# A change to a kernel

A Trainium2 kernel in Tile for eight cores. Each change is traced through the code before it is run; then its result is given, and at the end why.

## The inputs

From the reference program:

~~~python
D_MODEL = 1024
BATCH = 1
SEQ = 1024
DEPTH = 1
MIX_WIDTH = D_MODEL
POOL_WIDTH = MIX_WIDTH // 2
POOL_WINDOWS = (2, 4, 8, 16)
N_POOL_GROUPS = len(POOL_WINDOWS)
POOL_GROUP_WIDTH = POOL_WIDTH // N_POOL_GROUPS
ATTN_WIDTH = MIX_WIDTH - POOL_WIDTH
HEAD_DIM = 64
N_HEADS = ATTN_WIDTH // HEAD_DIM
IN_WIDTH = POOL_WIDTH + 3 * ATTN_WIDTH + N_HEADS
D_FF = 4 * D_MODEL
BLOCK_Q = 128
LN_EPS = 1e-5
NEG_INF = -1e30
ALPHA = float((2.0 * DEPTH) ** 0.25)
BETA = float((8.0 * DEPTH) ** -0.25)
kernel_name = "hybrid_pool_fox_postnorm_trunk"
_drawn_inputs = setup_float32
def setup_float32(seed: int = 0) -> dict:
    key = jax.random.key(0)
    ks = jax.random.split(key, 12)
    f32 = jnp.float32
    x = jax.random.normal(ks[0], (BATCH, SEQ, D_MODEL), f32)
    w_in = jax.random.normal(ks[1], (DEPTH, D_MODEL, IN_WIDTH), f32) * D_MODEL ** -0.5
    col_scale = np.ones((IN_WIDTH,), np.float32)
    col_scale[:POOL_WIDTH] = BETA
    col_scale[POOL_WIDTH + 2 * ATTN_WIDTH:POOL_WIDTH + 3 * ATTN_WIDTH] = BETA
    w_in = w_in * jnp.asarray(col_scale)
    b_f = 3.0 + 0.5 * jax.random.normal(ks[2], (DEPTH, N_HEADS), f32)
    pool_w = jax.random.normal(ks[3], (DEPTH, N_POOL_GROUPS, POOL_GROUP_WIDTH, POOL_GROUP_WIDTH), f32) * POOL_GROUP_WIDTH ** -0.5
    pool_scale = 1.0 + 0.1 * jax.random.normal(ks[4], (DEPTH, POOL_WIDTH), f32)
    w_out = jax.random.normal(ks[5], (DEPTH, MIX_WIDTH, D_MODEL), f32) * (MIX_WIDTH ** -0.5 * BETA)
    ln1_g = 1.0 + 0.05 * jax.random.normal(ks[6], (DEPTH, D_MODEL), f32)
    ln1_b = 0.02 * jax.random.normal(ks[7], (DEPTH, D_MODEL), f32)
    w_mlp1 = jax.random.normal(ks[8], (DEPTH, D_MODEL, D_FF), f32) * D_MODEL ** -0.5
    w_mlp2 = jax.random.normal(ks[9], (DEPTH, D_FF, D_MODEL), f32) * (D_FF ** -0.5 * BETA)
    ln2_g = 1.0 + 0.05 * jax.random.normal(ks[10], (DEPTH, D_MODEL), f32)
    ln2_b = 0.02 * jax.random.normal(ks[11], (DEPTH, D_MODEL), f32)
    return {"x": x, "w_in": w_in, "b_f": b_f, "pool_w": pool_w, "pool_scale": pool_scale,
            "w_out": w_out, "ln1_g": ln1_g, "ln1_b": ln1_b, "w_mlp1": w_mlp1,
            "w_mlp2": w_mlp2, "ln2_g": ln2_g, "ln2_b": ln2_b}
def setup_float32(seed=0):
    import zlib
    import numpy as np
    out = dict(_drawn_inputs(seed))
    spreads = {}
    factors = {'b_f': 32.216, 'pool_scale': 3.062, 'ln1_b': 2.752, 'ln2_b': 2.835}
    for name, (base, spread) in spreads.items():
        noise = np.random.default_rng([zlib.crc32(name.encode()), seed]).standard_normal(out[name].shape)
        drawn = base * np.exp(spread * noise) if base else spread * noise
        out[name] = __import__('jax').numpy.asarray(drawn.astype(out[name].dtype))
    for name, factor in factors.items():
        out[name] = (out[name] * factor).astype(out[name].dtype)
    return out
def setup_inputs():
    return {k: jnp.asarray(v).astype(jnp.bfloat16) for k, v in setup_float32(0).items()}
~~~

## The kernel

This version passes the check below.

~~~python
import concourse.bass as bass
import concourse.tile as tile
from concourse import mybir
ACT = mybir.ActivationFunctionType
ALU = mybir.AluOpType
AX = mybir.AxisListType
BF = mybir.dt.bfloat16
F32 = mybir.dt.float32
I32 = mybir.dt.int32
GROUP = [list(range(8))]
ALPHA = float(2.0 ** 0.25)
EPS = 1e-5
NEG = -1e30
ALL = ("core_a", "core_b", "hbm")
NC = 4
def input_shard_spec():
    return {
        "b_f": (None, ALL),
        "pool_w": (None, ("core_a", "core_b"), None, "hbm"),
        "pool_scale": (None, ALL),
        "w_out": (None, None, ALL),
        "ln1_g": (None, ALL),
        "ln1_b": (None, ALL),
        "w_mlp1": (None, None, ALL),
        "w_mlp2": (None, ALL, None),
    }
def kernel(tc, ins, outs):
    nc = tc.nc
    ds = bass.ds
    x = ins["x"][0]
    w_in, w_out = ins["w_in"][0], ins["w_out"][0]
    b_f, pool_w, pool_scale = ins["b_f"][0], ins["pool_w"][0], ins["pool_scale"][0]
    g1, b1, g2, b2 = (ins[k][0] for k in ("ln1_g", "ln1_b", "ln2_g", "ln2_b"))
    w1, w2 = ins["w_mlp1"][0], ins["w_mlp2"][0]
    out = outs[0][0]
    from contextlib import ExitStack
    es = ExitStack()
    sb = es.enter_context(tc.tile_pool(name="sb", bufs=1))
    pp = es.enter_context(tc.tile_pool(name="pp", bufs=2, space=bass.MemoryType.PSUM))
    nc.scalar.preload_act_table_set("natural_log_exp_and_others")
    E = mybir.EngineType
    es.enter_context(tc.manual_schedule(engines={E.PE, E.DVE, E.Activation, E.Pool}))
    wz = sb.tile([128, 512], BF, name="wz")
    nc.vector.memset(wz[:], 0.0)
    ident = sb.tile([128, 128], BF, name="ident")
    nc.gpsimd.memset(ident[:], 1.0)
    nc.gpsimd.affine_select(out=ident[:], in_=ident[:], compare_op=ALU.is_equal, fill=0.0, base=0, pattern=[[-1, 128]], channel_multiplier=1)
    xs = [sb.tile([128, 1024], BF, name=f"xs{i}") for i in range(8)]
    wqk = sb.tile([128, 8, 128], BF, name="wqk")
    wvf = sb.tile([128, 8, 65], BF, name="wvf")
    wu = sb.tile([128, 8, 128], BF, name="wu")
    pw = sb.tile([128, 64], BF, name="pw")
    bf_t = sb.tile([128, 1], BF, name="bf_t")
    cols = sb.tile([128, 3], BF, name="cols")
    wo = sb.tile([128, 8, 128], BF, name="wo")
    w1s = sb.tile([128, 8, 512], BF, name="w1s")
    w2s = sb.tile([128, 4, 1024], BF, name="w2s")
    gb2 = sb.tile([4, 2, 256], BF, name="gb2")
    win_v = w_in.rearrange("(c p) n -> p c n", p=128)
    vpid = nc.vector.partition_id()
    wtab = sb.tile([128, 4, 3], F32, name="wtab")
    for g in range(4):
        wn = 2 << g
        for i, val in enumerate((float(wn), 1.0 / wn, float(wn - 128))):
            nc.vector.memset(wtab[:, g, i:i + 1], val)
    wsel = sb.tile([128, 3], F32, name="wsel")
    nc.vector.tensor_copy(wsel[:].unsqueeze(1), wtab[:, ds(vpid // 2, 1), :])
    def ldx(i):
        nc.sync.dma_start(xs[i][:], x[128 * i:128 * i + 128, :])
    ldx(0)
    nc.sync.dma_start(bf_t[:], b_f.unsqueeze(0).to_broadcast([128, 1]))
    ldx(1)
    pid = nc.sync.partition_id()
    nc.sync.dma_start(wvf[:, :, 0:64], win_v[:, :, ds(pid * 64 + 1536, 64)])
    nc.sync.dma_start(wvf[:, :, 64:65], win_v[:, :, ds(pid + 2048, 1)])
    ldx(2)
    ldx(3)
    nc.sync.dma_start(wqk[:, :, 0:64], win_v[:, :, ds(pid * 64 + 512, 64)])
    nc.sync.dma_start(wqk[:, :, 64:128], win_v[:, :, ds(pid * 64 + 1024, 64)])
    ldx(4)
    ldx(5)
    nc.sync.dma_start(wu[:], win_v[:, :, ds((pid // 2) * 128, 128)])
    nc.sync.dma_start(pw[:], pool_w[0])
    ldx(6)
    ldx(7)
    nc.sync.dma_start(cols[0:64, 0:1], pool_scale.unsqueeze(1))
    nc.sync.dma_start(cols[:, 1:2], g1.unsqueeze(1))
    nc.sync.dma_start(cols[:, 2:3], b1.unsqueeze(1))
    nc.sync.dma_start(wo[0:64], w_out[0:512, :].rearrange("(h p) n -> p h n", p=64))
    nc.sync.dma_start(wo[64:128], w_out[512:1024, :].rearrange("(h p) n -> p h n", p=64))
    nc.sync.dma_start(w1s[:], w1.rearrange("(c p) n -> p c n", p=128))
    nc.sync.dma_start(w2s[:], w2.rearrange("(c p) n -> p c n", p=128))
    nc.sync.dma_start(gb2[:, 0, :], g2.rearrange("(b c) -> b c", b=4))
    nc.sync.dma_start(gb2[:, 1, :], b2.rearrange("(b c) -> b c", b=4))
    def psT(dt=BF):
        return pp.tile([128, 1024 if dt == BF else 512], dt, name="T")
    qT = sb.tile([128, 1024], BF, name="qT")
    kT = sb.tile([128, 1024], BF, name="kT")
    R = sb.tile([128, 8, 2, 64], BF, name="R")
    U = sb.tile([128, 8, 64], BF, name="U")
    tri = sb.tile([128, 128], F32, name="tri")
    onesf = sb.tile([128, 128], F32, name="onesf")
    mask12 = sb.tile([12, 4], BF, name="mask12")
    mneg = sb.tile([128, 128], BF, name="mneg")
    mnegT = sb.tile([128, 128], BF, name="mnegT")
    D0 = sb.tile([128, 128], BF, name="D0")
    D0f = sb.tile([128, 128], BF, name="D0f")
    D1 = sb.tile([128, 128], BF, name="D1")
    colf = sb.tile([128, 3], F32, name="colf")
    ssel = sb.tile([128, 2, 2], BF, name="ssel")
    csel = sb.tile([32, 2, 128], BF, name="csel")
    grpo = sb.tile([128, 128], F32, name="grpo")
    sel4 = sb.tile([4, 32, 4], BF, name="sel4")
    eps_t = sb.tile([128, 1], F32, name="eps_t")
    g_ = nc.gpsimd
    dif_i = sb.tile([128, 128], I32, name="dif_i")
    g_.iota(dif_i[:], pattern=[[1, 128]], base=0, channel_multiplier=-1)
    cnt_i = sb.tile([128, 128], I32, name="cnt_i")
    g_.iota(cnt_i[:], pattern=[[1, 128]], base=1, channel_multiplier=0)
    g_.memset(R[:, :, 0, :], 1.0)
    g_.memset(tri[:], 1.0)
    g_.affine_select(out=tri[:], in_=tri[:], compare_op=ALU.is_ge, fill=0.0, base=0, pattern=[[1, 128]], channel_multiplier=-1)
    g_.memset(onesf[:], 1.0)
    g_.memset(kT[64:96, :], 0.0)
    g_.memset(kT[96:97, :], 1.0)
    g_.memset(qT[64:96, :], 1.0)
    g_.memset(mneg[:], 0.0)
    g_.affine_select(out=mneg[:], in_=mneg[:], compare_op=ALU.is_ge, fill=NEG, base=0, pattern=[[-1, 128]], channel_multiplier=1)
    g_.memset(mnegT[:], 0.0)
    g_.affine_select(out=mnegT[:], in_=mnegT[:], compare_op=ALU.is_ge, fill=NEG, base=0, pattern=[[1, 128]], channel_multiplier=-1)
    g_.memset(ssel[:], 0.0)
    g_.memset(ssel[:, 0, 0:1], 1.0)
    g_.memset(ssel[:, 1, 1:2], 1.0)
    g_.memset(csel[:], 1.0 / 1024)
    g_.memset(eps_t[:], EPS)
    g_.memset(grpo[:], 0.25)
    gv = grpo[:].rearrange("p (x b) -> p x b", b=4)
    g_.affine_select(out=gv, in_=gv, compare_op=ALU.is_ge, fill=0.0, base=0, pattern=[[-4, 32], [0, 4]], channel_multiplier=1)
    g_.affine_select(out=gv, in_=gv, compare_op=ALU.is_ge, fill=0.0, base=3, pattern=[[4, 32], [0, 4]], channel_multiplier=-1)
    nc.vector.tensor_tensor(mask12[:], ident[0:12, 0:4], ident[0:12, 4:8], ALU.add)
    nc.vector.tensor_tensor(mask12[:], mask12[:], ident[0:12, 8:12], ALU.add)
    nc.vector.tensor_copy(sel4[:], ident[0:4, 0:4].unsqueeze(1).to_broadcast([4, 32, 4]))
    dif = sb.tile([128, 128], F32, name="dif")
    nc.gpsimd.tensor_copy(dif[:], dif_i[:])
    cnt = sb.tile([128, 128], F32, name="cnt")
    nc.gpsimd.tensor_copy(cnt[:], cnt_i[:])
    dt_ = sb.tile([128, 128], F32, name="dt_")
    dt2 = sb.tile([128, 128], F32, name="dt2")
    for p in range(2):
        par = ident[0:32, 0:32].rearrange("q (r p a) -> q p r a", p=2, a=2)[:, p]
        red = sb.tile([32, 1], F32, name=f"par{p}")
        nc.vector.tensor_reduce(red[:], par, AX.XY, ALU.add)
        g_.tensor_scalar(csel[:, p, :], csel[:, p, :], red[:], None, ALU.mult)
    def const_b():
        g_.tensor_scalar(cnt[:], cnt[:], wsel[:, 0:1], None, ALU.min)
        g_.tensor_scalar(dt_[:], dif[:], wsel[:, 0:1], None, ALU.is_lt)
        g_.tensor_scalar(D1[:], dif[:], wsel[:, 2:3], wsel[:, 1:2], ALU.is_lt, ALU.mult)
        g_.tensor_scalar(dif[:], dif[:], 0.0, None, ALU.is_ge)
        g_.tensor_tensor(dt_[:], dif[:], dt_[:], ALU.mult)
        g_.tensor_scalar(dif[:], dt_[:], wsel[:, 1:2], None, ALU.mult)
        g_.tensor_tensor(D0[:], dif[:], ident[:], ALU.subtract)
        nc.scalar.activation(cnt[:], cnt[:], ACT.Ln)
        nc.scalar.activation(cnt[:], cnt[:], ACT.Exp, scale=-1.0)
        g_.tensor_tensor(dt2[:], dt_[:], cnt[:], ALU.mult)
        g_.tensor_tensor(D0f[:], dt2[:], ident[:], ALU.subtract)
    def const_c():
        nc.vector.tensor_copy(colf[0:64, 0:1], cols[0:64, 0:1])
        nc.vector.tensor_copy(colf[:, 1:3], cols[:, 1:3])
    xT = sb.tile([128, 8, 1024], BF, name="xT")
    bff = sb.tile([128, 1], F32, name="bff")
    nc.scalar.copy(bff[:], bf_t[:])
    fcol = sb.tile([128, 8], F32, name="fcol")
    inc = sb.tile([128, 8], F32, name="inc")
    def tr(s):
        pT = psT()
        for c in range(8):
            nc.tensor.transpose(pT[:, 128 * c:128 * c + 128], xs[s][:, 128 * c:128 * c + 128], ident[:])
        trs[s] = pT
    trs = {}
    def trc(s, eng):
        src = trs[s][:].rearrange("p (c r) -> p c r", c=8)
        dst = xT[:, :, 128 * s:128 * s + 128]
        if eng:
            nc.scalar.copy(dst, src)
        else:
            nc.vector.tensor_copy(dst, src)
    def vf(s):
        pr = pp.tile([128, 65], F32, name="O")
        for c in range(8):
            nc.tensor.matmul(pr[:], lhsT=xT[:, c, 128 * s:128 * s + 128], rhs=wvf[:, c, :], start=(c == 0), stop=(c == 7))
        nc.scalar.activation(fcol[:, s:s + 1], pr[:, 64:65], ACT.Identity, bias=bff[:])
        nc.scalar.copy(R[:, s, 1, :], pr[:, 0:64])
    pqs = {}
    def qk_half(n, part):
        cs = slice(512 * n, 512 * n + 512)
        if part == 0:
            pqs[n] = pp.tile([128, 512], F32, name="M")
        pq = pqs[n]
        for c in range(4 * part, 4 * part + 4):
            nc.tensor.matmul(pq[:], lhsT=wqk[:, c, :], rhs=xT[:, c, cs], start=(c == 0), stop=(c == 7))
    def qk_copy(n):
        cs = slice(512 * n, 512 * n + 512)
        pq = pqs[n]
        nc.scalar.mul(qT[0:64, cs], pq[0:64, :], 0.125)
        nc.scalar.copy(kT[0:64, cs], pq[64:128, :])
    gst = {}
    def gate_a(n):
        hs = slice(4 * n, 4 * n + 4)
        f = fcol[:, hs]
        a = sb.tile([128, 4], F32, name=f"a{n}")
        nc.vector.scalar_tensor_tensor(a[:], f, -1.0, f, ALU.mult, ALU.max)
        e = sb.tile([128, 4], F32, name=f"e{n}")
        nc.scalar.activation(e[:], a[:], ACT.Exp, scale=-1.0)
        nc.scalar.activation(e[:], e[:], ACT.Ln, bias=1.0)
        gst[n] = e
    def gate_a2(n):
        hs = slice(4 * n, 4 * n + 4)
        f = fcol[:, hs]
        e = gst[n]
        ls = sb.tile([128, 4], F32, name=f"ls{n}")
        nc.vector.scalar_tensor_tensor(ls[:], f, 0.0, e[:], ALU.min, ALU.subtract)
        init = inc[:, 3:4] if n else 0.0
        nc.vector.tensor_tensor_scan(inc[:, hs], ls[:], ls[:], init, ALU.add, ALU.bypass)
        pref = sb.tile([128, 4], F32, name=f"pref{n}")
        nc.vector.tensor_tensor(pref[:], inc[:, hs], ls[:], ALU.subtract)
        gst[n] = (ls, pref)
    def gate_b(n):
        ls, pref = gst[n]
        pcf = pp.tile([128, 4], F32, name="O")
        nc.tensor.matmul(pcf[:], lhsT=tri[:], rhs=ls[:], start=True, stop=False)
        nc.tensor.matmul(pcf[:], lhsT=onesf[:], rhs=pref[:], start=False, stop=True)
        ncf = sb.tile([128, 4], F32, name=f"ncf{n}")
        nc.vector.tensor_scalar(ncf[:], pcf[:], -1.0, None, ALU.mult)
        c3 = sb.tile([128, 12], BF, name=f"c3{n}")
        r3 = sb.tile([128, 4], F32, name=f"r3{n}")
        nc.vector.tensor_copy(c3[:, 0:4], ncf[:])
        nc.vector.tensor_tensor(r3[:], ncf[:], c3[:, 0:4], ALU.subtract)
        nc.vector.tensor_copy(c3[:, 4:8], r3[:])
        nc.vector.tensor_tensor(c3[:, 8:12], r3[:], c3[:, 4:8], ALU.subtract)
        gst[n] = c3
    def gate_c(n):
        c3 = gst[n]
        pc3 = pp.tile([12, 128], BF, name="O")
        nc.tensor.transpose(pc3[:], c3[:], ident[:])
        nc.vector.tensor_tensor(
            kT[64:76, 512 * n:512 * n + 512].rearrange("p (b j) -> p b j", b=4),
            pc3[:].unsqueeze(1).to_broadcast([12, 4, 128]),
            mask12[:].unsqueeze(2).to_broadcast([12, 4, 128]),
            ALU.mult,
        )
    wuT = sb.tile([128, 1024], BF, name="wuT")
    wcu = sb.tile([128, 8, 64], BF, name="wcu")
    def pool_w_t():
        pT = psT()
        for c in range(8):
            nc.tensor.transpose(pT[:, 128 * c:128 * c + 128], wu[:, c, :], ident[:])
        nc.vector.tensor_copy(wuT[:], pT[:])
    def pool_w_m():
        pc = pp.tile([128, 8, 64], F32, name="M")
        for c in range(8):
            nc.tensor.matmul(pc[:, c, :], lhsT=wuT[:, 128 * c:128 * c + 128], rhs=pw[:], start=(c == 0), stop=(c == 7), skip_group_check=True)
        nc.scalar.copy(wcu[:], pc[:])
    def pool_proj(half):
        pu = pp.tile([128, 4, 64], F32, name="O")
        for i in range(4):
            s = 4 * half + i
            for c in range(8):
                nc.tensor.matmul(pu[:, i, :], lhsT=xT[:, c, 128 * s:128 * s + 128], rhs=wcu[:, c, :], start=(i == 0 and c == 0), stop=(i == 3 and c == 7), skip_group_check=True)
        nc.scalar.copy(U[:, 4 * half:4 * half + 4, :], pu[:])
    NSEM = 5 * NC
    mixT = [sb.tile([128, 256], BF, name=f"mixT{c}") for c in range(NC)]
    mixG = [sb.tile([128, 8, 256], BF, name=f"mixG{c}") for c in range(NC)]
    stS = [sb.tile([2, 2, 256], BF, name=f"stS{c}") for c in range(NC)]
    stG = [sb.tile([32, 256], BF, name=f"stG{c}") for c in range(NC)]
    x1S = [sb.tile([128, 256], BF, name=f"x1S{c}") for c in range(NC)]
    x1G = [sb.tile([128, 8, 256], BF, name=f"x1G{c}") for c in range(NC)]
    part = [[sb.tile([128, 1024], BF, name=f"xs{2 * c + j}") for j in range(2)] for c in range(NC)]
    zr = [sb.tile([128, 8, 256], BF, name=f"zr{c}") for c in range(NC)]
    oS = [sb.tile([128, 256], BF, name=f"oS{c}") for c in range(NC)]
    oG = [sb.tile([128, 8, 256], BF, name=f"oG{c}") for c in range(NC)]
    shared = mixG + stG + x1G + zr + oG
    xTs = sb.tile([128, 1024], BF, name="xTs")
    gbB = sb.tile([128, 2, 256], F32, name="gbB")
    with tc.collective(replica_groups=GROUP, shared_outs=[t[:] for t in shared], sems=NSEM) as cc:
        sems = [cc.sems[5 * c:5 * c + 5] for c in range(NC)]
        nmx, pts = {}, {}
        def s_blk(b):
            qs = slice(128 * b, 128 * b + 128)
            nk = 128 * (b + 1)
            nms = []
            for n0 in range(0, nk, 512):
                n1 = min(n0 + 512, nk)
                last = n1 == nk
                pS = pp.tile([128, 512], F32, name="T" if b >= 4 and n0 else "S")
                nc.tensor.matmul(pS[:, 0:n1 - n0], lhsT=qT[0:76, qs], rhs=kT[0:76, n0:n1], start=True, stop=not last)
                if last:
                    nc.tensor.matmul(pS[:, nk - 128 - n0:nk - n0], lhsT=ident[:], rhs=mneg[:], start=False, stop=True)
                nm = sb.tile([128, 1], F32 if nk > 512 else BF, name=f"nm{b}_{n0}")
                nc.vector.tensor_reduce(nm[:], pS[:, 0:n1 - n0], AX.X, ALU.max, negate=True)
                nms.append(nm)
            if len(nms) == 2:
                nm = sb.tile([128, 1], BF, name=f"nmc{b}")
                nc.vector.tensor_tensor(nm[:], nms[0][:], nms[1][:], ALU.min)
            nmx[b] = nm
        def nm_row(c):
            q0 = 256 * c
            pm = pp.tile([1, 256], F32, name="O")
            for j in range(2):
                nc.tensor.matmul(pm[:, 128 * j:128 * j + 128], lhsT=nmx[2 * c + j][:], rhs=ident[:], start=(j == 0), stop=(j == 1), skip_group_check=True)
            nc.scalar.copy(qT[96:97, q0:q0 + 256], pm[:])
        def st(c, k2):
            q0 = 256 * c
            nkb = 2 * c + 2
            if k2 == 0:
                pts[c] = sb.tile([128, 8, 256], BF, name="PT", bufs=2)
            PT = pts[c]
            pST = pp.tile([128, 2, 256], F32, name="S")
            for kb in (k2, k2 + 1):
                sl = slice(128 * kb, 128 * kb + 128)
                lastk = kb == nkb - 1
                qq = slice(q0 + 128, q0 + 256) if lastk else slice(q0, q0 + 256)
                dst = pST[:, 1, 0:128] if lastk else pST[:, kb - k2, :]
                nc.tensor.matmul(dst, lhsT=kT[0:97, sl], rhs=qT[0:97, qq], start=(kb == k2), stop=(kb == k2 + 1 and k2 + 2 < nkb), skip_group_check=True)
            if k2 + 2 == nkb:
                nc.tensor.matmul(pST[:, 0, 0:128], lhsT=ident[:], rhs=mnegT[:], start=False, stop=False, skip_group_check=True)
                nc.tensor.matmul(pST[:, 1, 0:128], lhsT=ident[:], rhs=mnegT[:], start=False, stop=True, skip_group_check=True)
                w = 384
            else:
                w = 512
            nc.scalar.activation(PT[:, k2:k2 + 2, :].rearrange("p a b -> p (a b)")[:, 0:w], pST[:].rearrange("p a b -> p (a b)")[:, 0:w], ACT.Exp)
        def pv(c):
            PT = pts[c]
            nkb = 2 * c + 2
            pO = pp.tile([128, 256], F32, name="O")
            for kb in range(nkb):
                lhsT = R[:, kb, :, :].rearrange("p a b -> p (a b)")
                if kb < nkb - 1:
                    nc.tensor.matmul(pO[:], lhsT=lhsT, rhs=PT[:, kb, :], start=(kb == 0), stop=False, skip_group_check=True)
                else:
                    nc.tensor.matmul(pO[:, 128:256], lhsT=lhsT, rhs=PT[:, kb, 0:128], start=False, stop=True, skip_group_check=True)
            rec = sb.tile([128, 256], F32, name="rec", bufs=4)
            nc.scalar.activation(rec[64:128, :], pO[0:64, :], ACT.Ln)
            nc.scalar.activation(rec[64:128, :], rec[64:128, :], ACT.Exp, scale=-1.0)
            pos[c] = (pO, rec)
        pos = {}
        def pv2(c):
            pO, rec = pos[c]
            nc.vector.tensor_tensor(mixT[c][64:128, :], pO[64:128, :], rec[64:128, :], ALU.mult)
        def pool_mix(c):
            pY = pp.tile([64, 256], F32, name="O")
            for j in range(2):
                b = 2 * c + j
                o_ = pY[:, 128 * j:128 * j + 128]
                nc.tensor.matmul(o_, lhsT=U[:, b, :], rhs=(D0f if b == 0 else D0)[:], start=(j == 0), stop=False, skip_group_check=True)
                if b:
                    nc.tensor.matmul(o_, lhsT=U[:, b - 1, :], rhs=D1[:], start=False, stop=(j == 1), skip_group_check=True)
            nc.vector.tensor_scalar(mixT[c][0:64, :], pY[:], colf[0:64, 0:1], None, ALU.mult)
        def send_mix(c):
            i = cc.remote_dma_broadcast_einops(mixG[c][:], mixT[c][:], remote_sem=sems[c][0], repeat="R p f -> S p R f")
            cc.wait_inc(sems[c][0], i, acquire=[mixG[c][:]])
        ys = {}
        def w_stage(c):
            pW = pp.tile([128, 256], F32, name="M")
            for h in range(8):
                nc.tensor.matmul(pW[:], lhsT=wo[:, h, :], rhs=mixG[c][:, h, :], start=(h == 0), stop=(h == 7))
            y = sb.tile([128, 256], F32, name="y", bufs=4)
            nc.vector.scalar_tensor_tensor(y[:], xTs[:, 256 * c:256 * c + 256], ALPHA, pW[:], ALU.mult, ALU.add)
            yb = sb.tile([128, 256], BF, name="yb", bufs=4)
            nc.vector.tensor_copy(yb[:], y[:])
            yq = sb.tile([128, 256], BF, name="yq", bufs=4)
            nc.scalar.activation(yq[:], y[:], ACT.Square)
            ys[c] = (y, yb, yq)
        def w_stat(c):
            y, yb, yq = ys[c]
            ps = pp.tile([2, 256], F32, name="M")
            nc.tensor.matmul(ps[:], lhsT=ssel[:, 0, :], rhs=yb[:], start=True, stop=False)
            nc.tensor.matmul(ps[:], lhsT=ssel[:, 1, :], rhs=yq[:], start=False, stop=True)
            nc.vector.tensor_copy(stS[c][:, 0, :], ps[:])
            nc.vector.tensor_tensor(stS[c][:, 1, :], ps[:], stS[c][:, 0, :], ALU.subtract)
            i = cc.remote_dma_broadcast_einops(stG[c][:], stS[c][:], remote_sem=sems[c][1], repeat="R p a f -> S (R p a) f")
            cc.wait_inc(sems[c][1], i, acquire=[stG[c][:]])
        def ln1_stage(c):
            y = ys[c][0]
            pm0 = pp.tile([128, 256], F32, name="M")
            nc.tensor.matmul(pm0[:], lhsT=csel[:, 0, :], rhs=stG[c][:], start=True, stop=True)
            pm1 = pp.tile([128, 256], F32, name="M")
            nc.tensor.matmul(pm1[:], lhsT=csel[:, 1, :], rhs=stG[c][:], start=True, stop=True)
            mu2 = sb.tile([128, 256], F32, name="mu2", bufs=2)
            nc.scalar.activation(mu2[:], pm0[:], ACT.Square)
            t = sb.tile([128, 256], F32, name="t", bufs=4)
            nc.vector.tensor_tensor(t[:], y[:], pm0[:], ALU.subtract)
            var = sb.tile([128, 256], F32, name="var", bufs=4)
            nc.vector.tensor_tensor(var[:], pm1[:], mu2[:], ALU.subtract)
            nc.vector.tensor_scalar(var[:], var[:], 0.0, None, ALU.max)
            nc.scalar.activation(var[:], var[:], ACT.Ln, bias=eps_t[:])
            nc.scalar.activation(var[:], var[:], ACT.Exp, scale=-0.5)
            l1[c] = (t, var)
        l1 = {}
        def ln1_b(c):
            t, var = l1[c]
            nc.vector.tensor_tensor(t[:], t[:], var[:], ALU.mult)
            nc.vector.tensor_scalar(x1S[c][:], t[:], colf[:, 1:2], colf[:, 2:3], ALU.mult, ALU.add)
            i = cc.remote_dma_broadcast_einops(x1G[c][:], x1S[c][:], remote_sem=sems[c][2], repeat="R p f -> S p R f")
            cc.wait_inc(sems[c][2], i, acquire=[x1G[c][:]])
        xrow = {}
        def resid(c):
            pT = pp.tile([128, 2, 128], BF, name="T")
            xr = sb.tile([128, 2, 128], BF, name="xr", bufs=4)
            for j in range(2):
                nc.tensor.transpose(pT[:, j, :], x1S[c][:, 128 * j:128 * j + 128], ident[:])
            nc.scalar.mul(xr[:], pT[:], ALPHA)
            xrow[c] = xr
        hts = {}
        def mlp1(c, f2):
            if f2 == 0:
                hts[c] = sb.tile([128, 4, 256], BF, name="hT", bufs=2)
            hT = hts[c]
            pH = pp.tile([128, 2, 256], F32, name="S")
            for i in range(2):
                f = 2 * f2 + i
                for k in range(8):
                    nc.tensor.matmul(pH[:, i, :], lhsT=w1s[:, k, 128 * f:128 * f + 128], rhs=x1G[c][:, k, :], start=(i == 0 and k == 0), stop=(i == 1 and k == 7), skip_group_check=True)
            rl = sb.tile([128, 2, 256], BF, name="rl", bufs=2)
            nc.scalar.activation(rl[:], pH[:], ACT.Relu)
            rls[c, f2] = rl
        rls = {}
        def sq(c, f2):
            rl, hT = rls[c, f2], hts[c]
            nc.vector.tensor_tensor(hT[:, 2 * f2:2 * f2 + 2, :], rl[:], rl[:], ALU.mult)
        def mlp2(c, j):
            hT = hts[c]
            for n in range(2):
                pz = pp.tile([128, 512], F32, name="T")
                for f in range(4):
                    nc.tensor.matmul(pz[:], lhsT=hT[:, f, 128 * j:128 * j + 128], rhs=w2s[:, f, 512 * n:512 * n + 512], start=(f == 0), stop=(f == 3))
                if n:
                    nc.scalar.copy(part[c][j][:, 512:1024], pz[:])
                else:
                    nc.vector.tensor_copy(part[c][j][:, 0:512], pz[:])
            pd = part[c][j][:].rearrange("p (s q) -> p s q", s=8)[:, ds(vpid, 1), :]
            nc.vector.tensor_tensor(pd, pd, xrow[c][:, j:j + 1, :], ALU.add)
            rs_tot[c] = rs_tot.get(c, 0) + cc.remote_dma_broadcast_einops(
                zr[c][64 * j:64 * j + 64, :, :], part[c][j][:].rearrange("p (b q) -> p b q", b=4), remote_sem=sems[c][3],
                rearrange="R (S a) b c -> S (a b) R c")
            if j:
                cc.wait_inc(sems[c][3], rs_tot[c], acquire=[zr[c][:]])
        rs_tot = {}
        def mlp(c):
            mlp1(c, 0)
            mlp1(c, 1)
            mlp2(c, 0)
            mlp2(c, 1)
        l2 = {}
        def ln2_a(c):
            pz = pp.tile([128, 256], F32, name="O")
            for r in range(8):
                nc.tensor.matmul(pz[:], lhsT=ident[:], rhs=zr[c][:, r, :], start=(r == 0), stop=(r == 7))
            st = sb.tile([128, 6], F32, name="st", bufs=2)
            nc.vector.bn_stats(st[:], pz[:])
            mv = sb.tile([128, 2], F32, name="mv", bufs=2)
            l2[c] = (pz, mv)
            nc.vector.bn_aggr(mv[:], st[:])
            nc.vector.scalar_tensor_tensor(mv[:, 1:2], mv[:, 0:1], mv[:, 0:1], mv[:, 1:2], ALU.mult, ALU.add)
        def ln2_b(c):
            pz, mv = l2[c]
            pg = pp.tile([128, 2], F32, name="O")
            nc.tensor.matmul(pg[:], lhsT=grpo[:], rhs=mv[:], start=True, stop=True)
            mg = sb.tile([128, 2], F32, name="mg", bufs=2)
            nc.vector.tensor_copy(mg[:], pg[:])
            m2 = sb.tile([128, 1], F32, name="m2", bufs=2)
            nc.vector.tensor_tensor(m2[:], mg[:, 0:1], mg[:, 0:1], ALU.mult)
            nc.vector.tensor_scalar(m2[:], mg[:, 1:2], m2[:], 0.0, ALU.subtract, ALU.max)
            nc.scalar.activation(m2[:], m2[:], ACT.Ln, bias=eps_t[:])
            nc.scalar.activation(m2[:], m2[:], ACT.Exp, scale=-0.5)
            o1 = sb.tile([128, 256], F32, name="o1", bufs=2)
            nc.vector.scalar_tensor_tensor(o1[:], pz[:], mg[:, 0:1], gbB[:, 0, :], ALU.subtract, ALU.mult)
            l2[c] = (o1, m2)
        def ln2_c(c):
            o1, m2 = l2[c]
            nc.vector.scalar_tensor_tensor(oS[c][:], o1[:], m2[:], gbB[:, 1, :], ALU.mult, ALU.add)
            i = cc.remote_dma_broadcast_einops(oG[c][:], oS[c][:], remote_sem=sems[c][4], repeat="R p f -> S p R f")
            cc.wait_inc(sems[c][4], i, acquire=[oG[c][:]])
            for j in range(2):
                r0 = 256 * c + 128 * j
                dst = out[r0:r0 + 128, :].rearrange("(S a) (b q) -> (a b) S q", S=8, b=4)
                nc.sync.dma_start(dst, oG[c][64 * j:64 * j + 64, :, :])
        pw0 = pp.tile([128, 512], F32, name="S")
        for i in range(7):
            nc.tensor.matmul(pw0[:], lhsT=wz[:, 0:128], rhs=wz[:], start=(i == 0), stop=(i == 6))
        tr(0)
        trc(0, 0)
        tr(1)
        trc(1, 0)
        vf(0)
        vf(1)
        tr(2)
        trc(2, 0)
        tr(3)
        trc(3, 0)
        vf(2)
        vf(3)
        gate_a(0)
        const_b()
        qk_half(0, 0)
        tr(4)
        gate_a2(0)
        trc(4, 0)
        gate_b(0)
        qk_half(0, 1)
        tr(5)
        trc(5, 1)
        gate_c(0)
        qk_copy(0)
        vf(4)
        pool_w_t()
        s_blk(0)
        s_blk(1)
        tr(6)
        s_blk(2)
        s_blk(3)
        trc(6, 0)
        vf(5)
        tr(7)
        trc(7, 0)
        nm_row(0)
        pool_w_m()
        nm_row(1)
        vf(6)
        st(0, 0)
        vf(7)
        st(1, 0)
        gate_a(1)
        st(1, 2)
        pv(0)
        pool_proj(0)
        gate_a2(1)
        pv2(0)
        qk_half(1, 0)
        pv(1)
        gate_b(1)
        const_c()
        pool_mix(0)
        send_mix(0)
        pv2(1)
        qk_half(1, 1)
        pool_mix(1)
        send_mix(1)
        gate_c(1)
        qk_copy(1)
        nc.vector.tensor_copy(xTs[:].unsqueeze(1), xT[:, ds(vpid, 1), :])
        pool_proj(1)
        s_blk(4)
        s_blk(5)
        w_stage(0)
        s_blk(6)
        nm_row(2)
        s_blk(7)
        w_stat(0)
        st(2, 0)
        st(2, 2)
        w_stage(1)
        nm_row(3)
        st(2, 4)
        w_stat(1)
        st(3, 0)
        pv(2)
        st(3, 2)
        ln1_stage(0)
        st(3, 4)
        pv2(2)
        pool_mix(2)
        send_mix(2)
        st(3, 6)
        ln1_b(0)
        pv(3)
        pv2(3)
        pool_mix(3)
        send_mix(3)
        ln1_stage(1)
        ln1_b(1)
        w_stage(2)
        w_stat(2)
        resid(0)
        mlp1(0, 0)
        w_stage(3)
        sq(0, 0)
        mlp1(0, 1)
        w_stat(3)
        ln1_stage(2)
        sq(0, 1)
        ln1_b(2)
        mlp2(0, 0)
        ln1_stage(3)
        ln1_b(3)
        mlp2(0, 1)
        pgb = pp.tile([128, 2, 256], F32, name="M")
        nc.tensor.matmul(pgb[:].rearrange("p a b -> p (a b)"), lhsT=sel4[:].rearrange("p a b -> p (a b)"), rhs=gb2[:].rearrange("p a b -> p (a b)"), start=True, stop=True)
        nc.scalar.copy(gbB[:], pgb[:])
        mlp1(1, 0)
        sq(1, 0)
        resid(1)
        mlp1(1, 1)
        sq(1, 1)
        ln2_a(0)
        mlp2(1, 0)
        ln2_b(0)
        ln2_c(0)
        mlp2(1, 1)
        resid(2)
        mlp1(2, 0)
        sq(2, 0)
        mlp1(2, 1)
        sq(2, 1)
        ln2_a(1)
        mlp2(2, 0)
        ln2_b(1)
        ln2_c(1)
        mlp2(2, 1)
        resid(3)
        mlp1(3, 0)
        sq(3, 0)
        mlp1(3, 1)
        sq(3, 1)
        ln2_a(2)
        mlp2(3, 0)
        ln2_b(2)
        ln2_c(2)
        mlp2(3, 1)
        ln2_a(3)
        ln2_b(3)
        ln2_c(3)
    es.close()
~~~

## The check

Each version is built for the chip and then run in the instruction-level simulator with its race detector on. The run must end, and the outputs must be finite and agree with the reference within bounds. A version can fail by a data race, a semaphore race, a deadlock, NaN or inf, wrong values, a read of memory that it has not written, or a refusal by the build. The simulator fills memory that was never written with NaN and refuses most reads of bytes that still belong to an earlier tile. Tile gives a tile its slot at its first write; tiles of one tag take their slots in the order in which the code first writes them, while other ready work may be reordered; a deadlock over slots is found when the kernel is built.

## Change 1, to the kernel above

~~~diff
--- before.py
+++ after.py
@@ -226,7 +226,7 @@
         gst[n] = (ls, pref)
     def gate_b(n):
         ls, pref = gst[n]
-        pcf = pp.tile([128, 4], F32, name="O")
+        pcf = pp.tile([128, 4], F32, name="M")
         nc.tensor.matmul(pcf[:], lhsT=tri[:], rhs=ls[:], start=True, stop=False)
         nc.tensor.matmul(pcf[:], lhsT=onesf[:], rhs=pref[:], start=False, stop=True)
         ncf = sb.tile([128, 4], F32, name=f"ncf{n}")
@@ -240,7 +240,7 @@
         gst[n] = c3
     def gate_c(n):
         c3 = gst[n]
-        pc3 = pp.tile([12, 128], BF, name="O")
+        pc3 = pp.tile([12, 128], BF, name="M")
         nc.tensor.transpose(pc3[:], c3[:], ident[:])
         nc.vector.tensor_tensor(
             kT[64:76, 512 * n:512 * n + 512].rearrange("p (b j) -> p b j", b=4),
@@ -261,7 +261,7 @@
             nc.tensor.matmul(pc[:, c, :], lhsT=wuT[:, 128 * c:128 * c + 128], rhs=pw[:], start=(c == 0), stop=(c == 7), skip_group_check=True)
         nc.scalar.copy(wcu[:], pc[:])
     def pool_proj(half):
-        pu = pp.tile([128, 4, 64], F32, name="O")
+        pu = pp.tile([128, 4, 64], F32, name="T")
         for i in range(4):
             s = 4 * half + i
             for c in range(8):
@@ -404,7 +404,7 @@
             cc.wait_inc(sems[c][2], i, acquire=[x1G[c][:]])
         xrow = {}
         def resid(c):
-            pT = pp.tile([128, 2, 128], BF, name="T")
+            pT = pp.tile([128, 2, 128], BF, name="M")
             xr = sb.tile([128, 2, 128], BF, name="xr", bufs=4)
             for j in range(2):
                 nc.tensor.transpose(pT[:, j, :], x1S[c][:, 128 * j:128 * j + 128], ident[:])
@@ -413,14 +413,14 @@
         hts = {}
         def mlp1(c, f2):
             if f2 == 0:
-                hts[c] = sb.tile([128, 4, 256], BF, name="hT", bufs=2)
+                hts[c] = sb.tile([128, 4, 256], BF, name="hT", bufs=3)
             hT = hts[c]
             pH = pp.tile([128, 2, 256], F32, name="S")
             for i in range(2):
                 f = 2 * f2 + i
                 for k in range(8):
                     nc.tensor.matmul(pH[:, i, :], lhsT=w1s[:, k, 128 * f:128 * f + 128], rhs=x1G[c][:, k, :], start=(i == 0 and k == 0), stop=(i == 1 and k == 7), skip_group_check=True)
-            rl = sb.tile([128, 2, 256], BF, name="rl", bufs=2)
+            rl = sb.tile([128, 2, 256], BF, name="rl", bufs=4)
             nc.scalar.activation(rl[:], pH[:], ACT.Relu)
             rls[c, f2] = rl
         rls = {}
@@ -452,9 +452,16 @@
             mlp2(c, 1)
         l2 = {}
         def ln2_a(c):
-            pz = pp.tile([128, 256], F32, name="O")
-            for r in range(8):
-                nc.tensor.matmul(pz[:], lhsT=ident[:], rhs=zr[c][:, r, :], start=(r == 0), stop=(r == 7))
+            if c == NC - 1:
+                pz = pp.tile([128, 256], F32, name="O")
+                for r in range(8):
+                    nc.tensor.matmul(pz[:], lhsT=ident[:], rhs=zr[c][:, r, :], start=(r == 0), stop=(r == 7))
+            else:
+                z4 = sb.tile([128, 4, 256], F32, name="z4")
+                nc.vector.tensor_tensor(z4[:], zr[c][:, 0:4, :], zr[c][:, 4:8, :], ALU.add)
+                nc.vector.tensor_tensor(z4[:, 0:2, :], z4[:, 0:2, :], z4[:, 2:4, :], ALU.add)
+                pz = sb.tile([128, 256], F32, name="pz", bufs=2)
+                nc.vector.tensor_tensor(pz[:], z4[:, 0, :], z4[:, 1, :], ALU.add)
             st = sb.tile([128, 6], F32, name="st", bufs=2)
             nc.vector.bn_stats(st[:], pz[:])
             mv = sb.tile([128, 2], F32, name="mv", bufs=2)
@@ -508,43 +515,43 @@
         gate_b(0)
         qk_half(0, 1)
         tr(5)
-        trc(5, 1)
         gate_c(0)
         qk_copy(0)
+        trc(5, 0)
         vf(4)
-        pool_w_t()
+        tr(6)
         s_blk(0)
         s_blk(1)
-        tr(6)
+        pool_w_t()
         s_blk(2)
+        trc(6, 0)
+        nm_row(0)
         s_blk(3)
-        trc(6, 0)
         vf(5)
         tr(7)
         trc(7, 0)
-        nm_row(0)
+        st(0, 0)
+        nm_row(1)
         pool_w_m()
-        nm_row(1)
         vf(6)
-        st(0, 0)
+        st(1, 0)
+        pv(0)
         vf(7)
-        st(1, 0)
         gate_a(1)
         st(1, 2)
-        pv(0)
         pool_proj(0)
+        pv2(0)
         gate_a2(1)
-        pv2(0)
         qk_half(1, 0)
-        pv(1)
-        gate_b(1)
-        const_c()
         pool_mix(0)
         send_mix(0)
+        pv(1)
+        pool_mix(1)
+        gate_b(1)
         pv2(1)
+        send_mix(1)
         qk_half(1, 1)
-        pool_mix(1)
-        send_mix(1)
+        const_c()
         gate_c(1)
         qk_copy(1)
         nc.vector.tensor_copy(xTs[:].unsqueeze(1), xT[:, ds(vpid, 1), :])
@@ -552,80 +559,80 @@
         s_blk(4)
         s_blk(5)
         w_stage(0)
+        nm_row(2)
         s_blk(6)
-        nm_row(2)
+        w_stat(0)
+        w_stage(1)
+        st(2, 0)
         s_blk(7)
-        w_stat(0)
-        st(2, 0)
+        w_stat(1)
         st(2, 2)
-        w_stage(1)
+        st(2, 4)
         nm_row(3)
-        st(2, 4)
-        w_stat(1)
+        ln1_stage(0)
         st(3, 0)
         pv(2)
+        ln1_b(0)
+        ln1_stage(1)
         st(3, 2)
-        ln1_stage(0)
-        st(3, 4)
         pv2(2)
         pool_mix(2)
         send_mix(2)
+        ln1_b(1)
+        st(3, 4)
         st(3, 6)
-        ln1_b(0)
         pv(3)
         pv2(3)
         pool_mix(3)
         send_mix(3)
-        ln1_stage(1)
-        ln1_b(1)
+        resid(0)
+        resid(1)
+        mlp1(0, 0)
+        sq(0, 0)
         w_stage(2)
+        mlp1(0, 1)
+        sq(0, 1)
         w_stat(2)
-        resid(0)
-        mlp1(0, 0)
         w_stage(3)
-        sq(0, 0)
-        mlp1(0, 1)
+        mlp1(1, 0)
+        sq(1, 0)
         w_stat(3)
         ln1_stage(2)
-        sq(0, 1)
+        mlp2(0, 0)
         ln1_b(2)
-        mlp2(0, 0)
+        mlp2(0, 1)
         ln1_stage(3)
+        mlp1(1, 1)
+        sq(1, 1)
         ln1_b(3)
-        mlp2(0, 1)
         pgb = pp.tile([128, 2, 256], F32, name="M")
         nc.tensor.matmul(pgb[:].rearrange("p a b -> p (a b)"), lhsT=sel4[:].rearrange("p a b -> p (a b)"), rhs=gb2[:].rearrange("p a b -> p (a b)"), start=True, stop=True)
         nc.scalar.copy(gbB[:], pgb[:])
-        mlp1(1, 0)
-        sq(1, 0)
-        resid(1)
-        mlp1(1, 1)
-        sq(1, 1)
+        resid(2)
+        resid(3)
+        mlp1(2, 0)
+        sq(2, 0)
+        mlp2(1, 0)
+        mlp2(1, 1)
         ln2_a(0)
-        mlp2(1, 0)
+        mlp1(2, 1)
+        sq(2, 1)
+        mlp1(3, 0)
+        sq(3, 0)
         ln2_b(0)
         ln2_c(0)
-        mlp2(1, 1)
-        resid(2)
-        mlp1(2, 0)
-        sq(2, 0)
-        mlp1(2, 1)
-        sq(2, 1)
+        mlp1(3, 1)
+        sq(3, 1)
+        mlp2(2, 0)
+        mlp2(2, 1)
         ln2_a(1)
-        mlp2(2, 0)
         ln2_b(1)
         ln2_c(1)
-        mlp2(2, 1)
-        resid(3)
-        mlp1(3, 0)
-        sq(3, 0)
-        mlp1(3, 1)
-        sq(3, 1)
+        mlp2(3, 0)
+        mlp2(3, 1)
         ln2_a(2)
-        mlp2(3, 0)
         ln2_b(2)
         ln2_c(2)
-        mlp2(3, 1)
         ln2_a(3)
         ln2_b(3)
         ln2_c(3)
~~~

### Trace

1. Hunks in order.
- `gate_b`: `pcf` moves from tag `O` to `M`.
- `gate_c`: `pc3` moves from `O` to `M`.
- `pool_proj`: `pu` moves from `O` to `T`.
- `resid`: `pT` moves from `T` to `M`.
- `mlp1`: `hT` goes from 2 to 3 slots, `rl` from 2 to 4.
- `ln2_a`: for `c < 3` the eight identity matmuls become three VectorE adds into new SBUF tiles `z4` (one slot) and `pz` (two slots).
- First order hunk: `trc(5)` moves to VectorE after `qk_copy(0)`. `pool_w_t`, `nm_row`, `st`, `pv`, `pool_mix`, `gate_b`, `send_mix` and `const_c` are reordered.
- Second order hunk: `w_stage`, `w_stat`, the LN1 steps, `resid`, the MLP and LN2 steps are reordered.

2. Tag `M`, first trips. `qk_half(0, 0)` takes one of two slots for `pq0`, held until `qk_copy(0)`. `pcf` takes the second and is freed by the `ncf` read. `pc3` then needs a slot while `pq0` is live. Can this lock? The slot of `pcf` is free by then. Had the choice been `pq0`'s slot, `qk_copy(0)` runs on ScalarE and needs only the matmuls of `qk_half(0, 1)`, which stand ahead of the transpose on TensorE. Either way there is progress.

3. Tag `M`, second round. `pool_w_m` follows `qk_copy(0)`. `pq1` opens at `qk_half(1, 0)`; `pcf` and `pc3` of `gate_b(1)` and `gate_c(1)` pass one after another through the other slot. `qk_copy(1)` precedes `w_stage(0)`. Later, `ln1_stage` holds `pm0` and `pm1` together, both read inside that function; `resid(0)` and `resid(1)` are read by `nc.scalar.mul` at once. No `M` tile is left open across two further allocations.

4. Tag `T`. `tr(6)` is live when `pool_w_t` allocates. `trc(5, 0)` is already in VectorE's list, so `tr(5)`'s slot comes free, and `pool_w_t` copies out directly. `pu` is 4 x 64 x 4 = 1024 bytes, within a 2 KiB bank, and comes after `trc(7, 0)`. `vf(5)` still follows `trc(5, 0)`.

5. Tag `O`. `pv(0)` holds `pO` across `vf(7)` only, then `pv2(0)` frees it. `pv(1)` holds one slot while `pool_mix(1)` uses the other, and `pv2(1)` follows. That is at most two live tiles.

6. Attention inputs. `st(0, 0)` reads row 96 of `qT`, written by `nm_row(0)` ahead of it; `st(1, 0)` follows `nm_row(1)`, which follows `s_blk(3)`. `kT[64:76, 0:512]` is written by `gate_c(0)`. `gate_a(1)` follows `vf(7)`. These reads all have an earlier writer.

7. The moved reader of `colf`. The new order is `qk_half(1, 0)`, `pool_mix(0)`, `send_mix(0)`, `pv(1)`, `pool_mix(1)`, `gate_b(1)`, `pv2(1)`, `send_mix(1)`, `qk_half(1, 1)`, `const_c()`. `pool_mix` ends with `nc.vector.tensor_scalar(mixT[c][0:64, :], pY[:], colf[0:64, 0:1], None, ALU.mult)`. Who writes `colf[0:64, 0:1]` before that? The only writer in the code is `const_c`: `nc.vector.tensor_copy(colf[0:64, 0:1], cols[0:64, 0:1])`. The `sb.tile` line for `colf` writes nothing.

8. Can a dependency reverse that order? Both instructions are on VectorE, whose order is manual, and `pool_mix(0)` and `pool_mix(1)` are traced ahead of `const_c`. A read followed by a write yields a write-after-read edge, which holds the write back behind the read. Nothing makes the read wait for a later write. Moreover `colf` gets its slot only at its first write, so at the first `pool_mix` it has no bytes of its own with contents. The per-partition scale for chunks 0 and 1 is therefore memory never written, on every schedule and every core. If the read were let through, NaN would go into `mixT[0]` and be broadcast by `send_mix(0)`; the read itself comes first.

9. Other `colf` users: `ln1_b(0)` reads columns 1 and 2 and follows `const_c`. `pool_mix(2)` and `pool_mix(3)` follow it too. The damage starts at chunk 0.

10. Later reorder. `mlp2(0, 0)` follows `sq(0, 0)` and `sq(0, 1)`; `mlp2(1, 0)` follows `sq(1, 1)`; `mlp2(2, 0)` follows `sq(2, 1)`. `hT` has chunks 1 and 2 live at `mlp1(2, 0)`, and 2 and 3 live at `mlp1(3, 0)`: within three slots. `resid(2)` and `resid(3)` follow `ln1_b(2)` and `ln1_b(3)`; `xr` has four slots. `gbB` is written before `ln2_b(0)`.

11. New adds in `ln2_a`. The operands are SBUF tiles starting at partition 0, so the two inputs share a quadrant; shapes are [128, 4, 256], [128, 2, 256] and [128, 256]. The acquire on `zr[c]` comes from `cc.wait_inc(sems[c][3], ...)` in `mlp2(c, 1)`, traced before each `ln2_a(c)`. `bn_stats` and the later subtraction accept an SBUF `pz`; its two slots cover one chunk at a time.

12. Space, per partition, small tiles rounded to 32 bytes. Inputs through `wsel`: 42560. `qT` through `par1`: 14016, giving 56576. `xT` through `wcu`, gate tiles included: 20000, giving 76576. Mix through `gbB`: 81920, giving 158496. Row-minimum tiles 512, `PT` 8192, `rec` 4096, `y` 4096, `yb` and `yq` 4096, `mu2` 2048, `t` and `var` 8192, `xr` 2048: 191776. `hT` 6144, `rl` 4096, `z4` 4096, `pz` 2048, LN2 small tiles 256, `o1` 2048: 210464. The Trainium skill puts usable space at about 208 KiB, so about 2,400 bytes remain. It is tight but fits by this count.

13. Weighing. The slot moves, the larger pools and the SBUF sum trees hold up. The `colf` read in `pool_mix(0)` ahead of its only writer is certain. NaN in the mix would be its consequence, and a space refusal is only a small doubt. The forecast is a failure at a read of unwritten memory, from `const_c()` having moved below `pool_mix(0)` and `pool_mix(1)`.

Verdict before the run: it reads memory that it has not written, or goes out of bounds (chance of passing: 3 in 100).

### Result

The version read memory that it had not written, or went out of bounds.

~~~text
concourse.bass_interp.WorkerFailure: Worker process crashed during simulation: 1 (exit code 1), 2 (exit code 1), 3 (exit code 1), 4 (exit code 1), 5 (exit code 1), 6 (exit code 1), 7 (exit code 1), 8 (exit code 1)
Worker 1 raised RuntimeError: Attempt to read data for sbuf tensor colf_181 (id: 40) accessed memory that's uninitialized
(The other workers' errors are in this exception's `raised`, and on stderr.)
~~~

## Trying a fix

Step 7 already found this: the unwritten tensor `colf_181` that the message names is `colf`, read by `pool_mix(0)` before `const_c()`, its only writer. The call has to precede the first reader. One move serves `pool_mix(1)` too; no other reader precedes its writer in the printed order.

~~~diff
--- before.py
+++ after.py
@@ -544,4 +544,5 @@
         gate_a2(1)
         qk_half(1, 0)
+        const_c()
         pool_mix(0)
         send_mix(0)
@@ -552,5 +553,4 @@
         send_mix(1)
         qk_half(1, 1)
-        const_c()
         gate_c(1)
         qk_copy(1)
~~~

With `const_c()` ahead of `pool_mix(0)`, every `colf` read has an earlier write in VectorE's order. The copies wait only for the `cols` loads, which depend on no compute, so no cycle arises. No tile or byte is added, and the build had already placed the tiles. What the early stop could still hide is a race or wrong value in the later reorder or the new adds; the slot counts and acquires there look sound. Chance of passing: 91 in 100.

The patched version passed the check.

The run confirms that the order of `const_c()` was the fault and that the rest of the change passes with it; the patched version was not run on a chip. The patch cures the fault and keeps the tag moves, larger pools and SBUF sums. It gives up the late place of all the `colf` copies, though `pool_mix` needs column 0 alone; leaving columns 1 and 2 late, still ahead of `ln1_b(0)`, was not tested.

## Why change 1 failed

The deciding rule, that a VectorE read of never-written SBUF memory is refused, comes from the check and the message. Before the change, `const_c()` stood just before `pool_mix(0)`, and VectorE's manual order kept it there. A chip would be harmed too (not run): by the code, chunks 0 and 1 of the pool half would be multiplied by leftover bytes instead of `pool_scale`, then broadcast by `send_mix`.

The trace in hindsight. The forecast was right, and steps 7 and 8 decided it. Step 3 is false in "No `M` tile is left open across two further allocations": `pq0` and `pq1` each stay open while `pcf` and then `pc3` are allocated, as steps 2 and 3 themselves describe. No deadlock followed, since `pcf` is read out before `pc3` is needed. The sum in step 12 recounts to 210464 bytes, about 2,400 below about 208 KiB. The patched version keeps the same tiles and tag moves, so its pass settles the space doubt and the slot doubts for the build and simulator.

To carry over. In straight code, a read does not wait for writes that stand after it. When calls are reordered, whether the writer or the reader is the one that moves, check for each moved call that every part of a tile it reads is written by an earlier call, and that every reader of what it writes still stands after it.
